# A change to a kernel

A Trainium2 kernel in Tile. Each change is traced through the code before it is run; then its result is given, and at the end why.

## The inputs

From the reference program:

~~~python
D_MODEL = 2048
BATCH = 1
SEQ = 256
DEPTH = 1
GRID_W = 64
MEM_LEN = 256
ATT_HEAD_DIM = 128
ATT_WIDTH = D_MODEL // 2
ATT_HEADS = ATT_WIDTH // ATT_HEAD_DIM
ATT_KV_HEADS = 2
Q_BLOCK = 128
ROPE_THETA = 10000.0
ML_WIDTH = D_MODEL - ATT_WIDTH
ML_HEADS = 4
ML_V_DIM = ML_WIDTH // ML_HEADS
ML_QK_DIM = ML_V_DIM // 2
ML_CHUNK = 64
MIX_WIDTH = ATT_WIDTH + ML_WIDTH
IN_SPLITS = (ATT_WIDTH, ATT_KV_HEADS * ATT_HEAD_DIM, ATT_KV_HEADS * ATT_HEAD_DIM,
             ML_HEADS * ML_QK_DIM, ML_HEADS * ML_QK_DIM, ML_WIDTH, ML_WIDTH,
             2 * ML_HEADS, 2 * ML_HEADS)
IN_TOTAL = sum(IN_SPLITS)
XA_HEADS = 4
XA_HEAD_DIM = D_MODEL // XA_HEADS
PEER_HEADS = 8
PEER_NKEYS = 128
PEER_EXPERTS = PEER_NKEYS * PEER_NKEYS
PEER_TOPK = 16
PEER_QDIM = 256
PEER_BLOCK = 128
ALPHA = (2.0 * DEPTH) ** 0.25
BETA = (8.0 * DEPTH) ** -0.25
LN_EPS = 1e-5
RMS_EPS = 1e-6
kernel_name = "hybrid_attn_mlstm_peer_encoder"
_first_inputs = setup_inputs
~~~

The reference program's inputs, by name, type and shape:

~~~text
x: float32 [1, 256, 2048]
mem: float32 [1, 256, 2048]
w_in: float32 [1, 2048, 4624]
b_igate: float32 [1, 2, 4]
b_fgate: float32 [1, 2, 4]
att_q_norm: float32 [1, 128]
att_k_norm: float32 [1, 128]
ml_norm: float32 [1, 1024]
w_out: float32 [1, 2048, 2048]
ln1_g: float32 [1, 2048]
ln1_b: float32 [1, 2048]
xa_wq: float32 [1, 2048, 2048]
xa_wk: float32 [1, 2048, 2048]
xa_wv: float32 [1, 2048, 2048]
xa_wo: float32 [1, 2048, 2048]
ln2_g: float32 [1, 2048]
ln2_b: float32 [1, 2048]
peer_wq: float32 [1, 2048, 2048]
peer_subkeys: float32 [1, 8, 2, 128, 128]
peer_u: float32 [1, 16384, 2048]
peer_v: float32 [1, 16384, 2048]
ln3_g: float32 [1, 2048]
ln3_b: float32 [1, 2048]
~~~

## The kernel

This version passes the check below. Parts that the changes do not touch are left out, as marked.

~~~python
import math
from collections import deque
from contextlib import ExitStack
import concourse.bass as bass
import concourse.tile as tile
from concourse import mybir
from concourse.masks import make_identity
# ... lines 8 to 13 stand in the diff
P = 128
T = 256
NT = 2
D = 2048
KT = D // P
ALPHA = 2.0 ** 0.25
LN_EPS = 1e-5
# ... lines 21 to 32 stand in the diff
    def dump(name, ap):
        if name in dbg:
            nc.sync.dma_start(dbg[name], ap)
    ctx = ExitStack()
    def pool(name, bufs=1, space=None, stack=ctx):
        kw = {"space": space} if space is not None else {}
        return stack.enter_context(tc.tile_pool(name=name, bufs=bufs, **kw))
    PS = bass.MemoryType.PSUM
    cp = pool("const")
    opB_p = pool("opB")
    acc_p = pool("acc")
    raw_p = pool("raw", 5)
    hi_p = pool("hi", 3)
    lo_p = pool("lo", 3)
# ... lines 47 to 49 left out
    dram = pool("dram", 1, bass.MemoryType.DRAM)
    def tp_tile(name):
        return ps_tp.tile([P, 512], F32, name=name, tag="tp")
    def ms_tile(name):
        return ps_ms.tile([P, 512], F32, name=name, tag="ms")
    def pj_tile(name):
        return ps_pj.tile([P, 512], F32, name=name, tag="pj")
    def raw_tile(name):
        return raw_p.tile([P, 2048], F32, name=name, tag="raw")
    S.preload_act_table_set("natural_log_exp_and_others")
    ident = cp.tile([P, P], F32, name="ident")
    make_identity(nc, ident)
    iota = cp.tile([P, P], F32, name="iota")
    G.iota(iota, [[1, P]], channel_multiplier=0, allow_small_or_imprecise_dtypes=True)
    eps_c = cp.tile([P, 2], F32, name="eps_c")
    G.memset(eps_c[:, 0:1], RMS_EPS)
    G.memset(eps_c[:, 1:2], LN_EPS)
    def copy_on(eng, dst, src):
        if eng == 0:
            S.copy(dst, src)
        else:
            V.tensor_copy(dst, src)
    def split(hi, lo, src):
        S.copy(hi, src)
        V.tensor_tensor(lo, src, hi.bitcast(F32), ALU.subtract)
    def rsqrt(dst, src, scale, eps_ap, tmp_pool, n, nm):
        v = tmp_pool.tile([P, n], F32, name=f"rsv_{nm}", tag=f"rsv{n}")
        t = tmp_pool.tile([P, n], F32, name=f"rst_{nm}", tag=f"rst{n}")
        V.tensor_scalar(v, src, scale, eps_ap, ALU.mult, ALU.add)
        S.activation(t, v, AF.Ln)
        S.activation(dst, t, AF.Exp, scale=-0.5)
        V.tensor_tensor(t, dst, dst, ALU.mult)
        V.tensor_tensor(t, t, v, ALU.mult)
        V.tensor_scalar(t, t, -0.5, 1.5, ALU.mult, ALU.add)
        V.tensor_tensor(dst, dst, t, ALU.mult)
    def new_op(p, nm):
        return (p.tile([P, KT, T], F32R, name=nm + "_h", tag="oph"),
                p.tile([P, KT, T], F32R, name=nm + "_l", tag="opl"))
    def op_chunk(op, src, kg, nm, parts=1):
        xs = raw_tile(f"{nm}s{kg}")[:, :1024].rearrange("p (k t) -> p k t", k=4)
        n = 4 // parts
        for i in range(parts):
            k = slice(i * n, i * n + n)
            nc.sync.dma_start(xs[:, k, :], src[kg][:, k, :])
            ko = slice(kg * 4 + i * n, kg * 4 + i * n + n)
            split(op[0][:, ko, :], op[1][:, ko, :], xs[:, k, :])
    def proj_gen(op, w, width, nm, consumer, ps_tile=None, before=None):
        ps = [(ps_tile or pj_tile)(f"{nm}_ps{t}") for t in range(NT)]
        for kg in range(4):
            if before is not None:
                before(kg)
            raw = raw_tile(f"{nm}_r{kg}").rearrange("p (k c) -> p k c", k=4)[:, :, :width]
            if before is not None and kg == 0:
                for k2 in range(4):
                    nc.scalar.dma_start(raw[:, k2, :], w[kg][:, k2, :])
            else:
                nc.sync.dma_start(raw, w[kg])
            for k2 in range(2):
                hi = hi_p.tile([P, 1024], F32R, name=f"{nm}_h{kg}{k2}", tag="hi")
                lo = lo_p.tile([P, 1024], F32R, name=f"{nm}_l{kg}{k2}", tag="lo")
                hv = hi.rearrange("p (k c) -> p k c", k=2)[:, :, :width]
                lv = lo.rearrange("p (k c) -> p k c", k=2)[:, :, :width]
                if before is not None and kg == 0:
                    for kk in range(2):
                        split(hv[:, kk, :], lv[:, kk, :], raw[:, 2 * k2 + kk, :])
                else:
                    split(hv, lv, raw[:, 2 * k2:2 * k2 + 2, :])
                for kk in range(2):
                    k = kg * 4 + k2 * 2 + kk
                    st, sp = k == 0, k == KT - 1
                    for t in range(NT):
                        s = slice(t * P, (t + 1) * P)
                        PE.matmul(ps[t][:, :width], op[0][:, k, s], hv[:, kk, :], start=st, stop=False)
                        PE.matmul(ps[t][:, :width], op[1][:, k, s], hv[:, kk, :], start=False, stop=False)
                    for t in range(NT):
                        s = slice(t * P, (t + 1) * P)
                        PE.matmul(ps[t][:, :width], op[0][:, k, s], lv[:, kk, :], start=False, stop=sp)
            if kg == 3:
                late.append(lambda: consumer(ps))
            yield
    late = deque()
    side = deque()
    def flush():
        while late:
            late.popleft()()
    def step(n, q=side, fl=True):
        if fl:
            flush()
        while n > 0 and q:
            if next(q[0], "end") == "end":
                q.popleft()
            else:
                n -= 1
    def proj(*a, n=0, **k):
        g = proj_gen(*a, **k)
        for i, _ in enumerate(g):
            step(n, fl=i < 3)
    def proj_pair(a, b, lead):
        ga, gb = proj_gen(*a), proj_gen(*b)
        for g, n in ((ga, lead), (gb, lead), (ga, 4 - lead), (gb, 4 - lead)):
            for _ in range(n):
# ... lines 151 to 156 stand in the diff
    ap_ = pool("attn", 1, None, st2)
    ap2 = pool("attn2", 2, None, st2)
    xop = new_op(opA_p, "xT")
    bgate = ap_.tile([P, 16], F32, name="bgate")
    tabc = ap_.tile([P, 2, NT, P], F32, name="tabc")
    tabs = ap_.tile([P, 2, NT, P], F32, name="tabs")
    mixop = new_op(opB_p, "mixT")
    hA = acc_p.tile([P, NT, D], F32, name="hA", tag="acc")
# ... lines 165 to 169 left out
    G.memset(mva[:, :, :, 256:257], 1.0)
    def to_hA(c0):
        def f(ps):
            for t in range(NT):
                copy_on(t, hA[:, t, c0:c0 + 512], ps[t])
        return f
    def softmax_rows(sp, p, nblk, scale, nm):
        mx = ap2x.tile([P, nblk], F32, name=f"mx{nm}", tag=f"mx{nblk}")
        ls = ap2x.tile([P, nblk], F32, name=f"ls{nm}", tag=f"ls{nblk}")
        V.tensor_reduce(mx, sp, AX.X, ALU.max)
        V.tensor_scalar(mx, mx, -scale, None, ALU.mult)
        for j in range(nblk):
            S.activation(p[:, j, :], sp[:, j, :], AF.Exp, bias=mx[:, j:j + 1], scale=scale,
# ... lines 183 to 187 left out
    def rope(parts, heads, nm):
        nh_ = len(heads)
        ss = ap_.tile([P, NT, nh_], F32, name=f"ss{nm}")
        for tt in range(NT):
# ... lines 192 to 196 left out
        rs = ap_.tile([P, NT, nh_], F32, name=f"rs{nm}")
        rsqrt(rs.rearrange("p a b -> p (a b)"), ss.rearrange("p a b -> p (a b)"),
              1.0 / P, eps_c[:, 0:1], ap_, NT * nh_, nm)
        for tt in range(NT):
            i0 = 0
            for h0, nh, w_ in parts:
                qv = hA[:, tt, h0 * P:(h0 + nh) * P].rearrange("p (h f) -> p h f", h=nh)
                V.tensor_tensor(qv, qv, rs[:, tt, i0:i0 + nh].unsqueeze(2).to_broadcast([P, nh, P]), ALU.mult)
                t1 = ap2.tile([P, 4, P], F32, name=f"rt1_{tt}{h0}", tag="rt1", bufs=1)[:, :nh]
# ... lines 206 to 218 left out
    def gqa(hps):
        def heads_T(dst, h0, nm):
            tp = tp_tile(nm)
# ... lines 222 to 229 left out
        scale = P ** -0.5
        for hp in hps:
# ... lines 232 to 236 left out
            for tt in range(NT):
                sp = ms_tile(f"gsp{hp}{tt}")
# ... lines 239 to 246 left out
            for j in range(2):
                tp = tp_tile(f"gpt{hp}{j}")
# ... lines 249 to 261 left out
    def mgates():
# ... lines 263 to 266 left out
        rows = raw_tile("gate_rows")
        li, lf, b = (rows[:4, i * 512:(i + 1) * 512].rearrange("p (a b) -> p a b", a=2) for i in range(3))
        zz = rows[:4, 1536:1536 + T]
        for dst, c0 in ((li, 0), (lf, 8)):
            tp = tp_tile(f"gtp{c0}")
# ... lines 272 to 294 left out
        tp = tp_tile("gcoltp")
# ... lines 296 to 305 left out
        G.affine_select(msk[:, 0, :], msk[:, 0, :], pattern=[[1, P]], compare_op=ALU.is_ge, fill=NEG,
                        base=0, channel_multiplier=-1)
        G.affine_select(msk[:, 1, :], msk[:, 1, :], pattern=[[-1, P]], compare_op=ALU.is_ge, fill=NEG,
                        base=0, channel_multiplier=1)
# ... lines 310 to 313 left out
    def mlstm(h):
        nM, col, sel, msk, hm, mss = (ml[k] for k in ("nM", "col", "sel", "msk", "hm", "mss"))
        qkT = ap2.tile([P, 2, T], F32, name=f"mqkT{h}", tag="mqkT")
        tp = tp_tile(f"mqkp{h}")
        for tt in range(NT):
# ... lines 319 to 322 left out
        for st in range(2):
# ... lines 324 to 329 left out
        for d in range(2):
            bc = tp_tile(f"mbc{h}{d}")
            PE.matmul(bc[:, :T], sel[:, h, :], nM[:, d, :], start=True, stop=True)
            dd = ap2.tile([P, 3, P], F32, name=f"mD{h}{d}", tag="mD")
# ... lines 334 to 344 left out
        for tt in range(NT):
            ps = []
            for d in range(2):
# ... lines 348 to 356 left out
                hv = hm[:, tt, h * 256:(h + 1) * 256]
# ... lines 358 to 364 left out
    def mlstm_out():
        hm, mss = ml["hm"], ml["mss"]
        rs = ap_.tile([P, NT, 4], F32, name="mrs")
        rsqrt(rs.rearrange("p a b -> p (a b)"), mss.rearrange("p a b -> p (a b)"),
              1.0 / 256, eps_c[:, 0:1], ap_, 8, "ml")
        for tt in range(NT):
# ... lines 371 to 374 left out
        for kp in range(4):
            tp = tp_tile(f"mltp{kp}")
# ... lines 377 to 380 left out
            sl = slice(8 + kp * 2, 10 + kp * 2)
# ... lines 382 to 385 left out
        S.activation(tmp, tmp, AF.Exp, scale=-1.0)
        S.activation(tmp, tmp, AF.Ln, bias=1.0)
# ... lines 388 to 411 left out
    def small_loads():
# ... lines 413 to 423 left out
        for w_ in range(2):
            V.tensor_tensor(tabc[:, w_], cs[:, 0], grow[:, w_].unsqueeze(1).to_broadcast([P, NT, P]), ALU.mult)
            for hf in range(2):
                dst = tabs[:, w_].rearrange("p n (g h f) -> p n g h f", g=2, h=2)
                sn = cs[:, 1].rearrange("p n (g h f) -> p n g h f", g=2, h=2)
                gr = grow[:, w_].rearrange("p (g h f) -> p g h f", g=2, h=2)
# ... lines 430 to 455 left out
    cr_ = pool("cross", 1, None, st2)
    cr2 = pool("cross2", 2, None, st2)
    ap2x = cr2
    res = acc_p.tile([P, NT, D], F32, name="res1", tag="acc")
    for tt in range(NT):
# ... lines 461 to 468 left out
    def ln_stats(bn, nm, pl):
        mv = pl.tile([P, NT, 2], F32, name=f"mv{nm}", tag="lnmv")
        rs = pl.tile([P, NT], F32, name=f"lrs{nm}", tag="lnrs")
        nb = pl.tile([P, NT], F32, name=f"lnb{nm}", tag="lnnb")
# ... lines 473 to 476 left out
        return rs, nb, mv
    def ln_to_op(op, bn, li_, nm, pl, pl2):
        rs, nb, mv = ln_stats(bn, nm, pl)
        for blk in range(4):
            c = slice(blk * 512, (blk + 1) * 512)
            S.activation(res[:, 0, c], res[:, 0, c], AF.Identity, bias=nb[:, 0:1], scale=rs[:, 0:1])
            V.tensor_scalar(res[:, 1, c], res[:, 1, c], rs[:, 1:2], nb[:, 1:2], ALU.mult, ALU.add)
            for kp in range(2):
                tp = tp_tile(f"{nm}tp{blk}{kp}")
                tm = pl2.tile([P, 2, T], F32, name=f"{nm}tm{blk}{kp}", tag="lntm")
                k0 = blk * 4 + kp * 2
                for j in range(2):
                    for tt in range(NT):
                        PE.transpose(tp[:, j * T + tt * P:j * T + (tt + 1) * P],
                                     res[:, tt, (k0 + j) * P:(k0 + j + 1) * P], ident)
                for j in range(2):
                    V.tensor_scalar(tm[:, j, :], tp[:, j * T:(j + 1) * T],
                                    lnc[:, 2 * li_, k0 + j:k0 + j + 1], lnc[:, 2 * li_ + 1, k0 + j:k0 + j + 1],
                                    ALU.mult, ALU.add)
                hv, lv = op[0][:, k0:k0 + 2, :], op[1][:, k0:k0 + 2, :]
                S.copy(hv, tm)
                V.tensor_tensor(lv, tm, hv.bitcast(F32), ALU.subtract)
    def ln_res(g_row, b_row, nm):
        gr = raw_tile(f"{nm}g")
        br = raw_tile(f"{nm}b")
        nc.sync.dma_start(gr, g_row.to_broadcast([P, D]))
        nc.sync.dma_start(br, b_row.to_broadcast([P, D]))
        for t in range(NT):
# ... lines 505 to 510 stand in the diff
    proj(*wo[3])
    flush()
    x1op = new_op(opB_p, "x1T")
    ln_to_op(x1op, bn1, 0, "l1", cr_, cr2)
    mop = new_op(opA_p, "memT")
    for kg in range(4):
        op_chunk(mop, memT, kg, "m")
    ckT = cr_.tile([P, KT, T], F32, name="ckT")
    cv = cr_.tile([P, NT, D], F32, name="cv")
    def block_T(dst, ps, nm):
        kb = cr2.tile([P, NT, 512], F32, name=f"kb{nm}", tag="kb")
        for t in range(NT):
            copy_on(t, kb[:, t, :], ps[t])
        for kp in range(2):
            tp = tp_tile(f"{nm}btp{kp}")
            for j in range(2):
                for tt in range(NT):
                    PE.transpose(tp[:, j * T + tt * P:j * T + (tt + 1) * P],
                                 kb[:, tt, (kp * 2 + j) * P:(kp * 2 + j + 1) * P], ident)
            copy_on(kp, dst[:, kp * 2:kp * 2 + 2, :], tp.rearrange("p (a b) -> p a b", a=2))
    for blk in range(4):
        proj(mop, xa_wk[blk], 512, f"wk{blk}",
             lambda ps, blk=blk: block_T(ckT[:, blk * 4:blk * 4 + 4, :], ps, f"k{blk}"))
    def c_v(blk):
        def f(ps):
            for t in range(NT):
                copy_on(t, cv[:, t, blk * 512:(blk + 1) * 512], ps[t])
# ... lines 538 to 543 left out
    def cross_head(h):
        def f(ps):
            qT = cr2.tile([P, 4, T], F32, name=f"cqT{h}", tag="cqT")
            block_T(qT, ps, f"q{h}")
            sp = ms_tile(f"csp{h}")
            for tt in range(NT):
                for k in range(4):
                    PE.matmul(sp[:, tt * T:(tt + 1) * T], qT[:, k, tt * P:(tt + 1) * P], ckT[:, h * 4 + k, :],
                              start=k == 0, stop=k == 3)
            p = cr2.tile([P, 2, T], F32, name=f"cp{h}", tag="cp")
            softmax_rows(sp.rearrange("p (a b) -> p a b", a=2), p, 2, 512 ** -0.5, f"c{h}")
            tp = tp_tile(f"cpt{h}")
            for sc in range(2):
                for tt in range(NT):
                    PE.transpose(tp[:, sc * T + tt * P:sc * T + (tt + 1) * P],
                                 p[:, tt, sc * P:(sc + 1) * P], ident)
            pT = cr2.tile([P, 2, T], F32, name=f"cpT{h}", tag="cpT")
            S.copy(pT.rearrange("p a b -> p (a b)"), tp)
            for kp in range(2):
                o = ms_tile(f"co{h}{kp}")
                for j in range(2):
                    c0 = h * 512 + (kp * 2 + j) * P
                    for sc in range(2):
                        PE.matmul(o[:, j * T:(j + 1) * T], cv[:, sc, c0:c0 + P], pT[:, sc, :],
                                  start=sc == 0, stop=sc == 1)
                sl = slice(h * 4 + kp * 2, h * 4 + kp * 2 + 2)
                split(oop[0][:, sl, :], oop[1][:, sl, :], o.rearrange("p (a b) -> p a b", a=2))
        return f
    for h in range(4):
        proj(x1op, xa_wq[h], 512, f"wq{h}", cross_head(h))
    flush()
    bn2 = cr_.tile([P, NT, 4, 6], F32, name="bn2")
    wx = [(oop, xa_wo[blk], 512, f"wx{blk}", add_res(bn2, blk)) for blk in range(4)]
    proj_pair(wx[0], wx[1], 3)
# ... lines 578 to 603 stand in the diff
        V.match_replace(scratch, vals[:, 0:8], src, -3.0e38)
        V.max(vals[:, 8:16], scratch)
        V.max_index(idx[:, 8:16], vals[:, 8:16], scratch)
    def topk1(blk, tt, sS):
        for j in range(4):
            scr = ta2.tile([P, P], F32, name=f"scr{blk}{tt}{j}", tag="scr")
            top16(tvs[tt][:, blk * 4 + j, :], tis[tt][:, blk * 4 + j, :], sS[:, j, :], scr)
            if j % 2:
                yield
    def c_pq(blk):
        def f(ps):
            qbT = raw_tile(f"pqb{blk}")
            qb = qbT[:, :1024].rearrange("p (n c) -> p n c", n=NT)
            for t in range(NT):
                copy_on(t, qb[:, t, :], ps[t])
            qT = qbT[:, 1024:].rearrange("p (k t) -> p k t", k=4)
            for kp in range(2):
                tp = tp_tile(f"pqtp{blk}{kp}")
                for j in range(2):
                    for tt in range(NT):
                        PE.transpose(tp[:, j * T + tt * P:j * T + (tt + 1) * P],
                                     qb[:, tt, (kp * 2 + j) * P:(kp * 2 + j + 1) * P], ident)
                copy_on(0, qT[:, kp * 2:kp * 2 + 2, :], tp.rearrange("p (a b) -> p a b", a=2))
            for tt in range(NT):
                sp = ms_tile(f"pss{blk}{tt}")
                for j in range(4):
                    PE.matmul(sp[:, j * P:(j + 1) * P], qT[:, j, tt * P:(tt + 1) * P], skT[:, blk * 4 + j, :],
                              start=True, stop=True)
                sS = ta2.tile([P, 4, P], F32, name=f"psS{blk}{tt}", tag="psS")
                S.copy(sS.rearrange("p a b -> p (a b)"), sp)
                side.append(topk1(blk, tt, sS))
# ... lines 635 to 650 stand in the diff
        V.tensor_copy(tf, tis[tt])
        tvv = tvs[tt].rearrange("p (h c) a -> p h c a", c=2)
        tff = tf.rearrange("p (h c) a -> p h c a", c=2)
        for hp in range(4):
            pos = ta2.tile([P, 2, 16], U32, name=f"pos{tt}{hp}", tag="pos")
            for j in range(2):
                h = hp * 2 + j
                cand = ta2.tile([P, 16, 16], F32, name=f"cand{tt}{h}", tag="cand")
                V.tensor_tensor(cand, tvv[:, h, 0, :].unsqueeze(2).to_broadcast([P, 16, 16]),
                                tvv[:, h, 1, :].unsqueeze(1).to_broadcast([P, 16, 16]), ALU.add)
                scr = ta2.tile([P, 256], F32, name=f"scc{tt}{h}", tag="scc")
                top16(bS[:, h, :], pos[:, j, :], cand.rearrange("p a b -> p (a b)"), scr)
                yield
            ab = ta2.tile([P, 2, 2, 16], U32, name=f"ab{tt}{hp}", tag="ab")
            V.tensor_scalar(ab[:, 0], pos, 4, None, ALU.logical_shift_right)
            V.tensor_scalar(ab[:, 1], pos, 15, None, ALU.bitwise_and)
            abf = ta2.tile([P, 2, 2, 16], F32, name=f"abf{tt}{hp}", tag="abf")
            V.tensor_copy(abf, ab)
            for c, dst in ((0, iF), (1, jF)):
                eq = ta2.tile([P, 32, 16], F32, name=f"eq{tt}{hp}{c}", tag="eq", bufs=1)
                V.tensor_tensor(eq, abf[:, c].rearrange("p h k -> p (h k)").unsqueeze(2).to_broadcast([P, 32, 16]),
                                iota[:, :16].unsqueeze(1).to_broadcast([P, 32, 16]), ALU.is_equal)
                for j in range(2):
                    ev = eq[:, j * 16:(j + 1) * 16, :]
                    G.tensor_tensor(ev, ev, tff[:, hp * 2 + j, c, :].unsqueeze(1).to_broadcast([P, 16, 16]),
                                    ALU.mult)
                V.tensor_reduce(dst[:, hp * 2:hp * 2 + 2, :].rearrange("p h k -> p (h k)"), eq, AX.X, ALU.add)
            yield
        mxs = ta2.tile([P, HEADS], F32, name=f"mxs{tt}", tag="mxs")
        V.tensor_copy(mxs, bS[:, :, 0])
        V.tensor_tensor(bS, bS, mxs.unsqueeze(2).to_broadcast([P, HEADS, 16]), ALU.subtract)
        S.activation(bS, bS, AF.Exp)
        V.tensor_reduce(mxs, bS, AX.X, ALU.add)
        V.reciprocal(mxs, mxs)
        V.tensor_tensor(bS, bS, mxs.unsqueeze(2).to_broadcast([P, HEADS, 16]), ALU.mult)
        tp = tp_tile(f"sltp{tt}")
        for i, src in enumerate((iF, jF, bS)):
            PE.transpose(tp[:, i * P:(i + 1) * P], src.rearrange("p h k -> p (h k)"), ident)
        V.tensor_copy(slT[:, :, tt * P:(tt + 1) * P], tp[:, :3 * P].rearrange("p (a b) -> p a b", a=3))
# ... lines 690 to 725 stand in the diff
    def lead_step(n, k):
        step(n)
        if not side and late_gates[0] < NT:
            side2.append(gates(late_gates[0]))
            late_gates[0] += 1
# ... lines 731 to 876 stand in the diff
_OUTS = [((1, 256, 2048), 'float32')]
def _rope_tables():
    import numpy as np
    t = np.arange(256)
    inv = (np.float32(10000.0) ** (-np.arange(32, dtype=np.float32) / np.float32(32))).astype(np.float32)
    ang_r = (t // 64).astype(np.float32)[:, None] * inv
# ... lines 883 to 886 left out
def _layout(inputs):
    import numpy as np
    a = {k: np.asarray(v) for k, v in inputs.items()}
    def blocks(w, width):
        return w.reshape(4, 4, P, -1, width).transpose(3, 0, 2, 1, 4)
    def cols(m):
        return m[0].T.reshape(4, 4, P, T).transpose(0, 2, 1, 3)
# ... lines 894 to 898 left out
    for n in ("ln1_g", "ln1_b"):
        r[n] = a[n]
    for n in ("xa_wq", "xa_wk", "xa_wv", "xa_wo"):
        r[n] = blocks(a[n][0], 512)
    for n in ("ln2_g", "ln2_b"):
        r[n] = a[n]
# ... lines 905 to 912 stand in the diff
    return {n: np.ascontiguousarray(v) for n, v in r.items()}
def kernel(**inputs):
    import numpy as _np
    import concourse.bacc as _bacc
    import concourse.tile as _tile
    from concourse import mybir as _mybir
# ... lines 919 to 921 left out
    for name, a in _layout(inputs).items():
        arrays[f"in_{name}_dram"] = a
        args.append(nc.dram_tensor(f"in_{name}_dram", a.shape, _mybir.dt.from_np(a.dtype), kind="ExternalInput").ap())
    for i, (shape, dtype) in enumerate(_OUTS):
        dt = _mybir.dt.from_np(_np.dtype(dtype))
        args.append(nc.dram_tensor(f"out_{i}_dram", shape, dt, kind="ExternalOutput").ap())
# ... lines 928 to 930 left out
    got = tuple(r.results[0][f"out_{i}_dram"] for i in range(len(_OUTS)))
    return got[0]
~~~

## The check

Each version is built for the chip and then run in the instruction-level simulator with its race detector on. The run must end, and the outputs must be finite and agree with the reference within bounds. A version can fail by a data race, a semaphore race, a deadlock, NaN or inf, wrong values, a read of memory that it has not written, or a refusal by the build. The simulator fills memory that was never written with NaN and refuses most reads of bytes that still belong to an earlier tile. Tile gives a tile its slot at its first write; tiles of one tag take their slots in the order in which the code first writes them, while other ready work may be reordered; a deadlock over slots is found when the kernel is built.

## Change 1, to the kernel above

~~~diff
--- before.py
+++ after.py
@@ -8,6 +8,7 @@
 F32 = mybir.dt.float32
 F32R = mybir.dt.float32r
 U32 = mybir.dt.uint32
+I32 = mybir.dt.int32
 AF = mybir.ActivationFunctionType
 ALU = mybir.AluOpType
 AX = mybir.AxisListType
@@ -21,12 +22,20 @@
 RMS_EPS = 1e-6
 NEG = -1.0e30
 HEADS = 8
-NQ = 32
-LEAD = 11
+NI = 128
+LEAD = 46
+VRATE = 1.9
+ROW = 132
+FAR = 65536.0
+BOUNDS = (0, 40, 76, 108, 128)
+CAPS = (26, 24, 21, 13)
+NC = len(CAPS)
+def chunk_of(i):
+    return max(c for c in range(NC) if BOUNDS[c] <= i)
 def body(tc, x, xT, memT, w_inA, w_inB, b_igate, b_fgate, att_q_norm, att_k_norm, ml_norm, w_out,
          ln1_g, ln1_b, xa_wq, xa_wk, xa_wv, xa_wo, ln2_g, ln2_b, lncol,
          peer_wq, subkeysT, peer_uT, peer_v, ln3_g, ln3_b, cos_t, sin_t, out,
-         dbg=None, nq=NQ):
+         dbg=None):
     nc = tc.nc
     V, S, G, PE = nc.vector, nc.scalar, nc.gpsimd, nc.tensor
     dbg = dbg or {}
@@ -151,6 +160,8 @@
                 next(g)
                 flush()
     lnc = cp.tile([P, 4, KT], F32, name="lnc")
+    acts = [[dram.tile([(BOUNDS[c + 1] - BOUNDS[c]) * P, ROW], F32, name=f"acts{c}{tt}") for tt in range(NT)]
+            for c in range(NC)]
     st1 = ExitStack()
     opA_p = pool("opA", 1, None, st1)
     st2 = ExitStack()
@@ -505,6 +516,15 @@
             G.tensor_tensor(res[:, t, :], res[:, t, :], gr, ALU.mult)
             G.tensor_tensor(res[:, t, :], res[:, t, :], br, ALU.add)
     bn1 = cr_.tile([P, NT, 4, 6], F32, name="bn1")
+    zr = cr_.tile([P, 8 * ROW], F32, name="zr")
+    G.memset(zr, 0.0)
+    for c in range(NC):
+        for tt in range(NT):
+            n = BOUNDS[c + 1] - BOUNDS[c]
+            av = acts[c][tt].rearrange("(p r) w -> p (r w)", p=P)
+            for r0 in range(0, n, 8):
+                w = min(8, n - r0) * ROW
+                nc.sync.dma_start(av[:, r0 * ROW:r0 * ROW + w], zr[:, :w])
     wo = [(mixop, w_out[blk], 512, f"wo{blk}", add_res(bn1, blk)) for blk in range(4)]
     proj_pair(wo[0], wo[1], 2)
     proj(*wo[2])
@@ -578,26 +598,36 @@
     proj(*wx[2])
     proj(*wx[3])
     flush()
-    x2op = new_op(opB_p, "x2T")
+    x2hl = opB_p.tile([P, KT, 2, T], F32R, name="x2T", tag="x2")
+    x2op = (x2hl[:, :, 0, :], x2hl[:, :, 1, :])
     ln_to_op(x2op, bn2, 1, "l2", cr_, cr2)
-    dump("x2_h", x2op[0].bitcast(F32))
-    dump("x2_l", x2op[1].bitcast(F32))
     st2.close()
     st1.close()
     stU = ExitStack()
-    ghp = pool("gh", min(LEAD, nq), None, stU)
+    big_p = pool("big", 6, None, stU)
     sm_ = pool("small", 1, None, stU)
     gd = dram.tile([P, 16, P, 16], F32, name="gate_dram")
+    def big_tile(name):
+        return big_p.tile([P, 2048], F32, name=name, tag="big")
+    idx = [sm_.tile([P, NI], U32, name=f"idx{t}") for t in range(NT)]
+    flag = sm_.tile([P, 1], I32, name="flag")
     stA = ExitStack()
     ta = pool("topA", 1, None, stA)
     ta2 = pool("topA2", 2, None, stA)
-    toh = pool("toh", 10, None, stA)
-    stgp = pool("stg", 2, None, stA)
+    toh = pool("toh", 2, None, stA)
     skT = raw_tile("skT").rearrange("p (h k) -> p h k", h=16)
     nc.sync.dma_start(skT, subkeysT)
     slT = ta.tile([P, 3, T], F32, name="slT")
     tvs = [ta.tile([P, 16, 16], F32, name=f"tv{t}") for t in range(NT)]
     tis = [ta.tile([P, 16, 16], U32, name=f"ti{t}") for t in range(NT)]
+    before_m = ta.tile([P, P], F32, name="before_m")
+    ones_m = ta.tile([P, P], F32, name="ones_m")
+    zero_m = ta.tile([P, P], F32, name="zero_m")
+    G.memset(before_m, 1.0)
+    G.affine_select(before_m, before_m, pattern=[[1, P]], compare_op=ALU.is_gt, fill=0.0,
+                    base=0, channel_multiplier=-1)
+    G.memset(ones_m, 1.0)
+    G.memset(zero_m, 0.0)
     def top16(vals, idx, src, scratch):
         V.max(vals[:, 0:8], src)
         V.max_index(idx[:, 0:8], vals[:, 0:8], src)
@@ -635,16 +665,33 @@
         return f
     for blk in range(4):
         proj(x2op, peer_wq[blk], 512, f"pq{blk}", c_pq(blk), n=1)
-    ghs = {}
-    def Ugen(q):
-        def done(h):
-            g = ghp.tile([P, NT, 512], F32, name=f"gh{q}", tag="gh")
-            for t in range(NT):
-                S.activation(g[:, t, :], h[t], AF.Gelu)
-            ghs[q] = g
-            if q == nq - 1:
-                tc.keep_in_program_order(S.preload_act_table_set("natural_log_exp_and_others"))
-        return proj_gen(x2op, peer_uT[q], 512, f"u{q}", done, ps_tile=pj_tile if q < LEAD else ms_tile)
+    hs = {}
+    def Ugen(i, ps_tile):
+        raw = raw_tile(f"u_r{i}").rearrange("p (k e) -> p k e", k=KT)
+        nc.sync.dma_start(raw, peer_uT[i])
+        ps = ps_tile(f"u_ps{i}")
+        for kh in range(2):
+            hi = hi_p.tile([P, 1024], F32R, name=f"u_h{i}{kh}", tag="hi")
+            lo = lo_p.tile([P, 1024], F32R, name=f"u_l{i}{kh}", tag="lo")
+            hv = hi.rearrange("p (k e) -> p k e", k=8)
+            lv = lo.rearrange("p (k e) -> p k e", k=8)
+            split(hv, lv, raw[:, kh * 8:kh * 8 + 8, :])
+            for kk in range(8):
+                k = kh * 8 + kk
+                PE.matmul(ps, hv[:, kk, :], x2hl[:, k].rearrange("p a t -> p (a t)"), start=k == 0, stop=False)
+                PE.matmul(ps[:, :T], lv[:, kk, :], x2hl[:, k, 0, :], start=False, stop=k == KT - 1)
+            if kh == 1:
+                def done():
+                    if i % 8 == 0:
+                        hs[i // 8] = big_tile(f"h{i // 8}").rearrange("p (i t) -> p i t", i=8)
+                    h = hs[i // 8][:, i % 8, :]
+                    S.copy(h, ps[:, T:])
+                    V.tensor_tensor(h, h, ps[:, :T], ALU.add)
+                    S.activation(h, h, AF.Gelu)
+                    if i == NI - 1:
+                        tc.keep_in_program_order(S.preload_act_table_set("natural_log_exp_and_others"))
+                late.append(done)
+            yield
     def topk2(tt):
         iF, jF, bS = (ta2.tile([P, HEADS, 16], F32, name=f"{n}{tt}", tag=n) for n in ("iF", "jF", "bS"))
         tf = ta2.tile([P, 16, 16], F32, name=f"tf{tt}", tag="tf", bufs=1)
@@ -690,36 +737,61 @@
         yield
     def gates(tt):
         pend = deque()
+        cnt = ta.tile([P, P], F32, name=f"cnt{tt}")
         def finish():
-            tch, t4, stg, ohs = pend.popleft()
+            tch, t4, stg, ohj, ohi = pend.popleft()
             gp = (tp_tile if t4 % 2 else ms_tile)(f"gp{tch}_{t4}")
-            for t1, (ohj, ohi) in enumerate(ohs):
-                PE.matmul(gp[:, t1 * P:(t1 + 1) * P], ohj, ohi, start=True, stop=True)
+            for t1 in range(4):
+                PE.matmul(gp[:, t1 * P:(t1 + 1) * P], ohj[:, t1, :], ohi[:, t1, :], start=True, stop=True)
             S.copy(stg[:, :, t4 * 4:(t4 + 1) * 4].rearrange("p i t -> p t i"),
                    gp.rearrange("p (t i) -> p t i", t=4))
             if t4 == 3:
                 nc.sync.dma_start(gd[:, tch], stg)
+                s8 = toh.tile([P, P, 8], F32, name=f"s8{tch}", tag="s8", bufs=1)
+                G.tensor_tensor(s8, stg[:, :, 0:8], stg[:, :, 8:16], ALU.add)
+                G.tensor_tensor(s8[:, :, 0:4], s8[:, :, 0:4], s8[:, :, 4:8], ALU.add)
+                G.tensor_tensor(s8[:, :, 0:2], s8[:, :, 0:2], s8[:, :, 2:4], ALU.add)
+                if tch % 8 == 0:
+                    G.tensor_tensor(cnt, s8[:, :, 0], s8[:, :, 1], ALU.add)
+                else:
+                    G.tensor_tensor(s8[:, :, 0], s8[:, :, 0], s8[:, :, 1], ALU.add)
+                    G.tensor_tensor(cnt, cnt, s8[:, :, 0], ALU.add)
         for tch in range(tt * 8, tt * 8 + 8):
-            stg = stgp.tile([P, P, 16], F32, name=f"stg{tch}", tag="stg")
+            stg = raw_tile(f"stg{tch}").rearrange("p (i t) -> p i t", t=16)
             for t4 in range(4):
-                ohs = []
-                for t1 in range(4):
-                    t = tch * 16 + t4 * 4 + t1
-                    ohj = toh.tile([P, P], F32, name=f"ohj{t}", tag="ohj")
-                    ohi = toh.tile([P, P], F32, name=f"ohi{t}", tag="ohi")
-                    V.tensor_scalar(ohj, iota, slT[:, 1, t:t + 1], slT[:, 2, t:t + 1], ALU.is_equal, ALU.mult)
-                    if t1 % 2:
-                        S.activation(ohi, iota, AF.Abs, bias=slT[:, 0, t:t + 1], scale=-1.0)
-                        S.activation(ohi, ohi, AF.Relu, bias=1.0, scale=-1.0)
-                    else:
-                        V.tensor_scalar(ohi, iota, slT[:, 0, t:t + 1], None, ALU.is_equal)
-                    ohs.append((ohj, ohi))
-                pend.append((tch, t4, stg, ohs))
+                t0 = tch * 16 + t4 * 4
+                ohj = toh.tile([P, 4, P], F32, name=f"ohj{t0}", tag="ohj")
+                ohi = toh.tile([P, 4, P], F32, name=f"ohi{t0}", tag="ohi")
+                io4 = iota.unsqueeze(1).to_broadcast([P, 4, P])
+                for dst, w in ((ohj, 1), (ohi, 0)):
+                    V.tensor_tensor(dst, io4, slT[:, w, t0:t0 + 4].unsqueeze(2).to_broadcast([P, 4, P]), ALU.is_equal)
+                G.tensor_tensor(ohj, ohj, slT[:, 2, t0:t0 + 4].unsqueeze(2).to_broadcast([P, 4, P]), ALU.mult)
+                pend.append((tch, t4, stg, ohj, ohi))
                 if len(pend) > 1:
                     finish()
                 yield
         while pend:
             finish()
+        V.tensor_scalar(cnt, cnt, 0.0, None, ALU.is_gt)
+        pp = tp_tile(f"pos{tt}")
+        PE.matmul(pp[:, 0:P], before_m, cnt, start=True, stop=True)
+        PE.matmul(pp[:, P:2 * P], ones_m, cnt, start=True, stop=True)
+        tot = ta.tile([P, 3, P], F32, name=f"tot{tt}")
+        V.tensor_copy(tot[:, 0:2, :], pp[:, :2 * P].rearrange("p (a b) -> p a b", a=2))
+        for c, (lo_, hi_) in enumerate(zip(BOUNDS, BOUNDS[1:])):
+            V.tensor_tensor_scan(tot[:, 2, lo_:hi_], tot[:, 1, lo_:hi_], zero_m[:, lo_:hi_], 0.0, ALU.add, ALU.add)
+            V.tensor_scalar(over[:, tt * NC + c:tt * NC + c + 1], tot[:, 2, hi_ - 1:hi_], CAPS[c] * P + 0.5, None,
+                            ALU.is_gt)
+        V.tensor_tensor(tot[:, 0, :], tot[:, 0, :], tot[:, 2, :], ALU.add)
+        V.tensor_tensor(tot[:, 0, :], tot[:, 0, :], tot[:, 1, :], ALU.subtract)
+        V.tensor_scalar(cnt, cnt, -FAR, FAR, ALU.mult, ALU.add)
+        V.tensor_tensor(tot[:, 0, :], tot[:, 0, :], cnt, ALU.add)
+        V.tensor_copy(idx[tt], tot[:, 0, :])
+        if tt == NT - 1:
+            V.tensor_reduce(over[:, 2 * NC:2 * NC + 1], over[:, :2 * NC], AX.X, ALU.max)
+            V.tensor_copy(flag, over[:, 2 * NC:2 * NC + 1])
+        yield
+    over = ta.tile([P, 2 * NC + 1], F32, name="over")
     side2 = deque()
     late.append(lambda: side.append(topk2(0)))
     late_gates = [0]
@@ -731,146 +803,156 @@
             if late_gates[0] < NT:
                 side.append(topk2(late_gates[0]))
         step(k, side2)
-    for q in range(min(LEAD, nq)):
-        if q == min(LEAD, nq) - 2:
+    for i in range(LEAD):
+        if i == LEAD - 8:
             ln_res(ln2_g, ln2_b, "l2r")
-        for i, _ in enumerate(Ugen(q)):
-            lead_step(1, 2 if q < 5 else 4)
+        for _ in Ugen(i, pj_tile):
+            lead_step(1, 1)
+    flush()
     while side or side2:
         lead_step(1, 2)
-    dump("slT", slT)
     stA.close()
     stV = ExitStack()
-    gp_ = pool("gate", 2, None, stV)
-    aop = pool("aop", 2, None, stV)
-    atp = pool("at", 2, None, stV)
+    rowp = pool("rows", 4, None, stV)
+    arp = pool("ar", 2, None, stV)
+    ahp = pool("ah", 2, None, stV)
     Gt = {}
-    am = {}
-    def Agen(q):
-        if q % 2 == 0:
-            gg = gp_.tile([P, 16, 8, 16], F32, name=f"G{q}", tag="G")
-            nc.sync.dma_start(gg, gd[:, :, q * 4:q * 4 + 8, :])
+    def Arow(i):
+        if i % 8 == 0:
+            gg = raw_tile(f"G{i // 8}").rearrange("p (c i t) -> p c i t", c=16, i=8)
+            nc.sync.dma_start(gg, gd[:, :, i:i + 8, :])
             Gt[0] = gg
-        gg = Gt[0]
-        ah = aop.tile([P, 4, T], F32R, name=f"ah{q}", tag="ah")
-        al = aop.tile([P, 4, T], F32R, name=f"al{q}", tag="al")
-        for b in range(2):
-            tp = tp_tile(f"ta{q}_{b}")
-            for a in range(2):
-                for t in range(NT):
-                    PE.transpose(tp[:, a * T + t * P:a * T + (t + 1) * P],
-                                 ghs[q][:, t, (2 * b + a) * P:(2 * b + a + 1) * P], ident)
-            at = atp.tile([P, 2, T], F32, name=f"at{q}_{b}", tag="at")
-            i0 = (q % 2) * 4 + 2 * b
-            for a in range(2):
-                V.tensor_tensor(at[:, a, :].rearrange("p (c t) -> p c t", c=16),
-                                tp[:, a * T:(a + 1) * T].rearrange("p (c t) -> p c t", c=16),
-                                gg[:, :, i0 + a, :], ALU.mult)
-            sl = slice(2 * b, 2 * b + 2)
-            S.copy(ah[:, sl, :], at)
-            V.tensor_tensor(al[:, sl, :], at, ah[:, sl, :].bitcast(F32), ALU.subtract)
-        am[q] = (ah, al)
-        ghs.pop(q)
-    def Vhalf(q, half):
-        free = q >= nq - LEAD and half == 1
-        o = [[(ms_tile if free and t == 0 else pj_tile)(f"o{t}{c}_{q}{half}") for c in range(2)] for t in range(NT)]
-        ah, al = am[q]
-        for ip in range(2):
-            v = raw_tile(f"v{q}_{half}_{ip}").rearrange("p (i d) -> p i d", i=2)
-            nc.sync.dma_start(v, peer_v[q, half, ip])
-            for ii in range(2):
-                a = ip * 2 + ii
-                vh = hi_p.tile([P, 1024], F32R, name=f"vh{q}{half}{a}", tag="hi")
-                vl = lo_p.tile([P, 1024], F32R, name=f"vl{q}{half}{a}", tag="lo")
-                S.copy(vh, v[:, ii, :])
-                V.tensor_tensor(vl, v[:, ii, :], vh.bitcast(F32), ALU.subtract)
-                st, sp = a == 0, a == 3
-                for t in range(NT):
-                    s = slice(t * P, (t + 1) * P)
-                    for c in range(2):
-                        dd = slice(c * 512, (c + 1) * 512)
-                        PE.matmul(o[t][c], ah[:, a, s], vh[:, dd], start=st, stop=False)
-                        PE.matmul(o[t][c], al[:, a, s], vh[:, dd], start=False, stop=False)
-                for t in range(NT):
-                    s = slice(t * P, (t + 1) * P)
-                    for c in range(2):
-                        dd = slice(c * 512, (c + 1) * 512)
-                        PE.matmul(o[t][c], ah[:, a, s], vl[:, dd], start=False, stop=sp)
-        for t in range(NT):
-            for c in range(2):
-                dd = slice(half * 1024 + c * 512, half * 1024 + (c + 1) * 512)
-                if q == 0:
-                    V.scalar_tensor_tensor(res[:, t, dd], res[:, t, dd], ALPHA, o[t][c], ALU.mult, ALU.add)
-                else:
-                    V.tensor_tensor(res[:, t, dd], res[:, t, dd], o[t][c], ALU.add)
-                if q == nq - 1:
-                    V.bn_stats(bn3[:, t, half * 2 + c, :], res[:, t, dd])
-    def Vlast(q):
-        ah, al = am[q]
-        o = [[(ms_tile if t == 0 else pj_tile)(f"o{t}{c}_last") for c in range(2)] for t in range(NT)]
-        spare = gp_.tile([P, 2, 1024], F32R, name="vspare", tag="G")
-        hl = []
-        for ip in range(2):
-            v = raw_tile(f"v{q}_1_{ip}").rearrange("p (i d) -> p i d", i=2)
-            nc.sync.dma_start(v, peer_v[q, 1, ip])
-            for ii in range(2):
-                if not hl:
-                    vh, vl = spare[:, 0, :], spare[:, 1, :]
-                else:
-                    vh = hi_p.tile([P, 1024], F32R, name=f"vhl{ip}{ii}", tag="hi")
-                    vl = lo_p.tile([P, 1024], F32R, name=f"vll{ip}{ii}", tag="lo")
-                split(vh, vl, v[:, ii, :])
-                hl.append((vh, vl))
-        order = [(a, c) for a in range(2) for c in range(2)] + [(a, c) for c in range(2) for a in (2, 3)]
-        for t in range(NT):
-            s = slice(t * P, (t + 1) * P)
-            for a, c in order:
-                vh, vl = hl[a]
-                dd = slice(c * 512, (c + 1) * 512)
-                for i, (l, r) in enumerate(((ah, vh), (al, vh), (ah, vl))):
-                    tc.keep_in_program_order(PE.matmul(o[t][c], l[:, a, s], r[:, dd], start=a == 0 and i == 0,
-                                                       stop=a == 3 and i == 2))
-            for c in range(2):
-                dd = slice(1024 + c * 512, 1024 + (c + 1) * 512)
-                V.tensor_tensor(res[:, t, dd], res[:, t, dd], o[t][c], ALU.add)
-                V.bn_stats(bn3[:, t, 2 + c, :], res[:, t, dd])
-            ln_out(t)
-    def ln_out(t):
-        mv = sm_.tile([P, 2], F32, name=f"mvo{t}")
-        rs = sm_.tile([P, 1], F32, name=f"rso{t}")
-        nb = sm_.tile([P, 1], F32, name=f"nbo{t}")
+        r = rowp.tile([P, NT, ROW], F32, name=f"row{i}", tag="row")
+        G.iota(r[:, :, P:P + 1].bitcast(I32), [[0, NT], [0, 1]], base=i * P, channel_multiplier=1)
+        V.tensor_tensor(r[:, :, :P].rearrange("p n (c t) -> p n c t", c=8),
+                        hs[i // 8][:, i % 8, :].rearrange("p (n c t) -> p n c t", n=NT, c=8),
+                        Gt[0][:, :, i % 8, :].rearrange("p (n c) t -> p n c t", n=NT), ALU.mult)
+        c = chunk_of(i)
+        for tt in range(NT):
+            G.indirect_dma_start(out=acts[c][tt], out_offset=bass.IndirectOffsetOnAxis(ap=idx[tt][:, i:i + 1], axis=0),
+                                 in_=r[:, tt, :], in_offset=None,
+                                 bounds_check=(BOUNDS[c + 1] - BOUNDS[c]) * P - 1, oob_is_err=False)
+        if i % 8 == 7:
+            hs.pop(i // 8)
+    bn3 = sm_.tile([P, NT, 4, 6], F32, name="bn3")
+    def Vtiles(c, tt, g0, g1, nm, o, tile_=None):
+        n = g1 - g0
+        for s0 in range(0, n, 4):
+            w = min(4, n - s0)
+            ar = arp.tile([P, 4, ROW], F32, name=f"ar{nm}{s0}", tag="ar")[:, :w]
+            r0 = (g0 + s0) * P
+            nc.sync.dma_start(ar, acts[c][tt][r0:r0 + w * P, :].rearrange("(g p) w -> p g w", p=P))
+            ah = ahp.tile([P, 4, P], F32R, name=f"ah{nm}{s0}", tag="ah")
+            al = ahp.tile([P, 4, P], F32R, name=f"al{nm}{s0}", tag="al")
+            split(ah[:, :w], al[:, :w], ar[:, :, :P])
+            for a in range(w):
+                v = big_tile(f"v{nm}{s0}{a}")
+                G.indirect_dma_start(out=v, out_offset=None, in_=peer_v,
+                                     in_offset=bass.IndirectOffsetOnAxis(ap=ar[:, a, P:P + 1].bitcast(U32), axis=0),
+                                     bounds_check=NI * P - 1, oob_is_err=False)
+                st, sp = s0 + a == 0, s0 + a == n - 1
+                for half in range(2):
+                    vh = hi_p.tile([P, 1024], F32R, name=f"vh{nm}{s0}{a}{half}", tag="hi")
+                    vl = lo_p.tile([P, 1024], F32R, name=f"vl{nm}{s0}{a}{half}", tag="lo")
+                    split(vh, vl, v[:, half * 1024:(half + 1) * 1024])
+                    for cc in range(2):
+                        dd = slice(cc * 512, (cc + 1) * 512)
+                        PE.matmul(o[half * 2 + cc], ah[:, a], vh[:, dd], start=st, stop=False)
+                        PE.matmul(o[half * 2 + cc], al[:, a], vh[:, dd], start=False, stop=False)
+                    for cc in range(2):
+                        dd = slice(cc * 512, (cc + 1) * 512)
+                        PE.matmul(o[half * 2 + cc], ah[:, a], vl[:, dd], start=False, stop=sp)
+                    yield
+    def add_out(tt, o, first, stats):
+        for cc in range(4):
+            dd = slice(cc * 512, (cc + 1) * 512)
+            if first:
+                V.scalar_tensor_tensor(res[:, tt, dd], res[:, tt, dd], ALPHA, o[cc], ALU.mult, ALU.add)
+            else:
+                V.tensor_tensor(res[:, tt, dd], res[:, tt, dd], o[cc], ALU.add)
+            if stats:
+                V.bn_stats(bn3[:, tt, cc, :], res[:, tt, dd])
+    def Vgen():
+        for c in range(NC):
+            for tt in range(NT):
+                o = [pj_tile(f"o{c}{tt}{cc}") for cc in range(4)]
+                yield c
+                for _ in Vtiles(c, tt, 0, CAPS[c], f"{c}{tt}_", o):
+                    yield c
+                add_out(tt, o, c == 0, c == NC - 1)
+                if c == NC - 1:
+                    ln_out(tt, "m")
+    def ln_out(t, nm):
+        mv = sm_.tile([P, 2], F32, name=f"mvo{nm}{t}")
+        rs = sm_.tile([P, 1], F32, name=f"rso{nm}{t}")
+        nb = sm_.tile([P, 1], F32, name=f"nbo{nm}{t}")
+        if "g" not in l3:
+            l3["g"], l3["b"] = raw_tile("l3g"), raw_tile("l3b")
+            nc.sync.dma_start(l3["g"], ln3_g.to_broadcast([P, D]))
+            nc.sync.dma_start(l3["b"], ln3_b.to_broadcast([P, D]))
+        gr, br = l3["g"], l3["b"]
+        y = raw_tile(f"y{nm}{t}")
         V.bn_aggr(mv, bn3[:, t])
-        rsqrt(rs, mv[:, 1:2], 1.0, eps_c[:, 1:2], sm_, 1, f"o{t}")
+        rsqrt(rs, mv[:, 1:2], 1.0, eps_c[:, 1:2], sm_, 1, f"o{nm}{t}")
         V.scalar_tensor_tensor(nb, mv[:, 0:1], -1.0, rs, ALU.mult, ALU.mult)
         for blk in range(4):
             c = slice(blk * 512, (blk + 1) * 512)
             r = res[:, t, c]
             if blk > 1 - t:
-                V.scalar_tensor_tensor(r, r, mv[:, 0:1], gr[:, c], ALU.subtract, ALU.mult)
-                V.scalar_tensor_tensor(r, r, rs, br[:, c], ALU.mult, ALU.add)
+                V.scalar_tensor_tensor(y[:, c], r, mv[:, 0:1], gr[:, c], ALU.subtract, ALU.mult)
+                V.scalar_tensor_tensor(y[:, c], y[:, c], rs, br[:, c], ALU.mult, ALU.add)
             else:
-                S.activation(r, r, AF.Identity, bias=nb, scale=rs)
-                G.tensor_tensor(r, r, gr[:, c], ALU.mult)
-                G.tensor_tensor(r, r, br[:, c], ALU.add)
-            nc.sync.dma_start(out[0, t * P:(t + 1) * P, c], r)
-    bn3 = sm_.tile([P, NT, 4, 6], F32, name="bn3")
-    for q in range(nq):
-        ug = Ugen(q + LEAD) if q + LEAD < nq else iter(())
-        if q == 0:
-            Agen(q)
-        for half in range(2):
-            if half == 1 and q + 1 < nq:
-                Agen(q + 1)
-            if q == nq - 1 and half == 1:
-                gr, br = raw_tile("l3g"), raw_tile("l3b")
-                nc.sync.dma_start(gr, ln3_g.to_broadcast([P, D]))
-                nc.sync.dma_start(br, ln3_b.to_broadcast([P, D]))
-                Vlast(q)
-            else:
-                Vhalf(q, half)
-            next(ug, None)
-            next(ug, None)
-        flush()
+                S.activation(y[:, c], r, AF.Identity, bias=nb, scale=rs)
+                G.tensor_tensor(y[:, c], y[:, c], gr[:, c], ALU.mult)
+                G.tensor_tensor(y[:, c], y[:, c], br[:, c], ALU.add)
+            nc.sync.dma_start(out[0, t * P:(t + 1) * P, c], y[:, c])
+    l3 = {}
+    vg = Vgen()
+    ready = [-1]
+    done_a = [0]
+    waiting = [None]
+    def a_step(n, upto):
+        while n > 0 and done_a[0] < upto:
+            Arow(done_a[0])
+            done_a[0] += 1
+            n -= 1
+        while ready[0] + 1 < NC and done_a[0] >= BOUNDS[ready[0] + 2]:
+            ready[0] += 1
+    def v_step(n):
+        while n > 0:
+            if waiting[0] is not None and waiting[0] > ready[0]:
+                return
+            got = next(vg, "end")
+            if got == "end":
+                return
+            waiting[0] = got
+            n -= 1
+    credit = 0.0
+    for i in range(LEAD, NI):
+        for _ in Ugen(i, ms_tile):
+            flush()
+            a_step(2, i)
+            credit = min(credit + VRATE, 8.0)
+            n = int(credit)
+            v_step(n)
+            credit -= n
+    flush()
+    while done_a[0] < NI:
+        a_step(1, NI)
+        v_step(1)
+    v_step(10 ** 6)
+    more = nc.values_load(flag[0:1, 0:1], min_val=0, max_val=1)
+    with tc.If(more > 0):
+        l3.clear()
+        for c in range(NC):
+            for tt in range(NT):
+                if BOUNDS[c + 1] - BOUNDS[c] > CAPS[c]:
+                    o = [pj_tile(f"x{c}{tt}{cc}") for cc in range(4)]
+                    for _ in Vtiles(c, tt, CAPS[c], BOUNDS[c + 1] - BOUNDS[c], f"x{c}{tt}_", o):
+                        pass
+                    add_out(tt, o, False, c == NC - 1)
+        for tt in range(NT):
+            ln_out(tt, "x")
     stV.close()
     stU.close()
     ctx.close()
@@ -905,8 +987,8 @@
     r["lncol"] = np.stack([a[n].reshape(KT, P).T for n in ("ln1_g", "ln1_b", "ln2_g", "ln2_b")], 1)
     r["peer_wq"] = blocks(a["peer_wq"][0], 512)
     r["subkeysT"] = a["peer_subkeys"][0].reshape(16, P, P).transpose(2, 0, 1)
-    r["peer_uT"] = a["peer_u"][0].reshape(NQ, 512, 4, 4, P).transpose(0, 2, 4, 3, 1)
-    r["peer_v"] = a["peer_v"][0].reshape(NQ, 2, 2, P, 2, 1024).transpose(0, 4, 1, 3, 2, 5)
+    r["peer_uT"] = a["peer_u"][0].reshape(NI, P, KT, P).transpose(0, 3, 2, 1)
+    r["peer_v"] = a["peer_v"][0]
     for n in ("ln3_g", "ln3_b"):
         r[n] = a[n]
     r["cos"], r["sin"] = _rope_tables()
~~~

### Trace

1. The hunks in order.
 - Constants: `NQ` goes; `NI=128`, `LEAD=46`, `BOUNDS`, `CAPS` and `ROW=132` come in.
 - Eight DRAM tiles `acts{c}{tt}`.
 - `zr` `[P, 8*ROW]` F32 in `cr_`, memset and copied into `acts`.
 - `x2hl`, one tile with the new tag `x2` in `opB_p`, replaces the `oph`/`opl` pair for x2.
 - `big_p` (6 x 8 KiB) replaces `ghp`; `idx`, `flag` and three mask tiles are added; `toh` goes to 2 buffers; `stg` moves to the `raw` tag.
 - `Ugen` is per expert row, output `[j, t]` in one bank.
 - `gates` adds counts, prefix sums and `over`.
 - The V phase scatters and gathers rows; a conditional tail follows.
 - `_layout` changes `peer_uT` and `peer_v`.

2. Layouts. `reshape(NI, P, KT, P).transpose(0, 3, 2, 1)` gives `[i, d, k, j]`, and `raw` is viewed as `p (k e)` with k=16, e=128, which is 2048 elements. `hv[:, kk, :]` is `[d, j]` and the moving operand is `[d, 512]` (hi then lo of x2). `ps` is `[j, 512]`, one 2 KiB bank. The first matmul, k=0, has `start=True` over all 512 columns. Columns `T:` never see `stop=True`; the Trainium skill's PSUM page says the last flag has no effect on hardware, so the numbers stand. `done` adds the two halves: xh·uh + xh·ul + xl·uh. Closed.

3. Positions. `affine_select` with value m−k, `is_gt`, leaves `before_m[k,m]=1` for k<m, so `pp[:, 0:P]` is the exclusive count down the partitions. `ones_m` gives column totals. The scan runs within each chunk, and adding it then subtracting the column total gives chunk-exclusive offsets. For i=0, j=0 the position is 0; for i=40 the scan restarts at 0 and goes to `acts[1]`. Where `cnt` is 0 the index gains 65536, beyond `n*P-1` (5119 for chunk 0), so the row is skipped. Valid indices are unique inside one scatter. Closed.

4. Could unwritten `acts` rows be read? The zero fill covers n rows per partition: n=40 takes r0=0,8,16,24,32; n=36 ends with w=4*132. All rows are covered. A zero row gives expert index 0 with coefficient 0, a harmless gather of row 0. `r[:, :, P+1:]` has columns 129 to 131, which the iota and the multiply do not write, yet the scatter sends `r[:, tt, :]` whole. The printed code writes `:P` by `V.tensor_tensor` and `P:P+1` by `G.iota`; nothing writes 129..131. So the scatter of i=0 reads three never-written words per token block in its `rowp` slot. The slot is fresh space of a pool opened after `stA.close()`. This is a candidate failure at run time, met only if the build finishes.

5. Space comes before any run, so the two moved allocations are added up. Is there room for `zr` in the cross phase? Per partition, bytes:
 - `raw` 5*8192 = 40960; `hi` 3*4096 = 12288; `lo` 12288; `acc` 2*2048*4 = 16384.
 - `opB` `oph`+`opl` 2*16*256*4 = 32768; `opA` the same, 32768. Running total 147456.
 - `ckT` 16384 and `cv` 16384: 180224.
 - `cross2`, 2 buffers each: `kb` 8192, `lntm` 4096, `cqT` 8192, `cp` 4096, `cpT` 4096: 28672, giving 208896.
 - const: `ident` 512, `iota` 512, `eps_c` 8, `lnc` 256: 210184.
 The Trainium skill's SBUF page gives about 208 KiB usable, 212992 bytes. Before the change 2808 bytes remain, less small statistics tiles. `zr` takes 8*132*4 = 4224. The total is 214408, over by 1416. Tiles on left-out lines could only add.

6. Does `x2` share the old x1 slots? `tag="x2"` differs from `oph` and `opl`, and without `offset=` slots are shared only within a tag. `opB_p` stays open to the end and holds mixT and x1T under the old tags. So `opB` needs 32768 + 16*2*256*4 = 65536. The cross phase then needs 214408 + 32768 = 247176 bytes, far over.

7. Test of the same count in the selection phase:
 - const 1288, `raw`+`hi`+`lo`+`acc` 81920, `opB` 65536: 148744.
 - `big` 49152: 197896. `idx` 1024 and `flag` 4: 198924.
 - `topA`: `slT` 3072, `tvs` 2048, `tis` 2048, masks 1536, `cnt` 1024, `tot` 3072, `over` 36: 12836, giving 211760.
 - `topA2`: `scr` 1024, `psS` 4096, `iF`/`jF`/`bS` 3072, `tf` 1024, `pos` 256, `cand` 2048, `scc` 2048, `ab` 512, `abf` 512, `eq` 2048, `mxs` 64: 16704, giving 228464.
 - `toh`: `ohj` 4096, `ohi` 4096, `s8` 4096: 240752.
 This also exceeds 212992. With a 32768-byte `opB` it would be 207984 and fit, so the new tag alone breaks this phase.

8. Is the way of counting sound against the passing code? Its selection phase: 1288 + 81920 + 32768 + `gh` 11*4096 = 45056, making 161032; `topA` 7168; `topA2` 16704; `toh` 10*2*512 = 10240; `stg` 16384. The sum is 211528, just under 212992. The count agrees with a kernel that passes and was filled to the limit.

9. Could the slots of `oph`/`opl` be handed over after x1's last reader? Slots are assigned per tag at first write from that tag's `bufs`. A space released by one tag to another inside an open pool is not described, so this is the one uncertainty in the space finding.

10. Remaining places, briefly. PSUM: `o` takes four `pj` tiles per (c, tt) and the U rows then use `ms_tile`; the PSUM pool sizes are on left-out lines. The conditional tail reloads `l3` and adds only the rows beyond `CAPS`, `res` still holding the pre-normalisation sum because `ln_out` writes `y`. `v_step` holds back a chunk's tiles until `ready` reaches it. These close.

11. Ranking. The build meets space first: opB doubled by `tag="x2"` exceeds the partition in both phases, and `zr` alone exceeds it in the cross phase. Behind it stands the unwritten tail of `row` in the scatter, a read of memory never written, which would surface if slots turned out to be reusable across tags. The forecast is a refusal by the build for lack of SBUF space.

Verdict before the run: the build refuses it (chance of passing: 10 in 100).

### Result

The version was refused by the build.

~~~text
ValueError: Not enough space for pool "attn" with 31.84375 kb per partition, max_allocated=0 in MemoryType.SB. There was 30.5625 kb per partition left
  Pool allocated at kernel.py:48
  line 1011, in kernel: body(tc, *args)
  line 958, in body: ctx.close()
~~~

## Trying a fix

Step 6 found it: `tag="x2"` gives `opB` a third slot of 32 KiB beside `oph` and `opl`, so `attn` finds 30.5625 of its 31.84375 kb. Step 5 found the same excess in `zr`. One shared tag and a `raw` tile mend both.

~~~diff
--- before.py
+++ after.py
@@ -93,6 +93,6 @@
         V.tensor_tensor(dst, dst, t, ALU.mult)
     def new_op(p, nm):
-        return (p.tile([P, KT, T], F32R, name=nm + "_h", tag="oph"),
-                p.tile([P, KT, T], F32R, name=nm + "_l", tag="opl"))
+        hl = p.tile([P, 2, KT, T], F32R, name=nm, tag="op")
+        return hl[:, 0, :, :], hl[:, 1, :, :]
     def op_chunk(op, src, kg, nm, parts=1):
         xs = raw_tile(f"{nm}s{kg}")[:, :1024].rearrange("p (k t) -> p k t", k=4)
@@ -517,5 +517,5 @@
             G.tensor_tensor(res[:, t, :], res[:, t, :], br, ALU.add)
     bn1 = cr_.tile([P, NT, 4, 6], F32, name="bn1")
-    zr = cr_.tile([P, 8 * ROW], F32, name="zr")
+    zr = raw_tile("zr")[:, :8 * ROW]
     G.memset(zr, 0.0)
     for c in range(NC):
@@ -599,5 +599,5 @@
     proj(*wx[3])
     flush()
-    x2hl = opB_p.tile([P, KT, 2, T], F32R, name="x2T", tag="x2")
+    x2hl = opB_p.tile([P, KT, 2, T], F32R, name="x2T", tag="op")
     x2op = (x2hl[:, :, 0, :], x2hl[:, :, 1, :])
     ln_to_op(x2op, bn2, 1, "l2", cr_, cr2)
~~~

All operands of `opB` now share one slot of 32768 bytes, which returns 32 KiB to `attn`, the cross phase and the selection phase. `zr` borrows a `raw` slot until its copies end. Left-out lines may hold more tiles or use the operands otherwise. The larger risk is the hidden fault of step 4: columns 129 to 131 of `row` are scattered without having been written. Chance of passing: 30 in 100.

The patched version read memory that it had not written, or went out of bounds.

~~~text
RuntimeError: Attempt to read data for sbuf tensor row0_9904 (id: 1449) accessed memory that's potentially conflicting with
  - slT_5701 (line 620, 
~~~

### A second try, on top of the first

The build now finishes, so the space fault of the first try is gone and the one it hid shows. The message is a read of `row0` that meets bytes still belonging to `slT`. For i=0, `Arow` writes columns 0 to 127 of each token block by the multiply and column 128 by `G.iota`. `ROW` is 132, and `G.indirect_dma_start` reads `r[:, tt, :]` whole, so columns 129 to 131 of both blocks are read without a write. `rowp` opens after `stA.close()`, and its slot lies over `slT` of the closed `topA`. The change brought in both `ROW` and this scatter. This repair writes those three columns in every new `row` tile. Doing so at the producer keeps the scattered row as wide as the row of `acts`, which narrowing the source would not. The printed readers of `ar` stay inside what their loads write.

~~~diff
--- before.py
+++ after.py
@@ -824,4 +824,5 @@
             Gt[0] = gg
         r = rowp.tile([P, NT, ROW], F32, name=f"row{i}", tag="row")
+        G.memset(r[:, :, P + 1:], 0.0)
         G.iota(r[:, :, P:P + 1].bitcast(I32), [[0, NT], [0, 1]], base=i * P, channel_multiplier=1)
         V.tensor_tensor(r[:, :, :P].rearrange("p n (c t) -> p n c t", c=8),
~~~

The memset, iota and multiply together now write all 132 columns of both blocks before either scatter reads them, so no byte of `slT` remains under the read. The memset adds no tile and no space, and touches no column that the others write. The remaining risk lies in later code that has not run yet: indirect DMAs through `acts`, the gather of `peer_v`, and the conditional tail with its register load. Chance of passing: 70 in 100.

The patched version passed the check.

The pass confirms the written tail for the check; the patched version was not run on a chip, and whether the conditional tail ran is not shown. The first try cures the space fault that stopped the build. The memset of the second try only quiets the check, since no printed line uses the padding in a result. The first try also called the excess of step 5 the same one, but that count is of the cross phase, and no message reports it. The shared tag makes the high and low halves of an operand give up their space together, in `opA` too, and `zr` borrows a `raw` slot. Moving `zr` was not tested alone. Nothing of the change is dropped.

## Why change 1 failed

The deciding rule is Tile's own: without `offset=`, slots are shared only within a tag, and a pool reserves the slots of all its tags for as long as it is open. Before the change mixT and x1T, and x2 after them, took the `oph` and `opl` slots in turn, so their separate lifetimes cost no extra bytes. `opB` is open from before `attn` to the end, so a tag first written late still shrinks that earlier phase.

The runs showed a second rule. A new tile does not inherit written data from the space it lands on, and a DMA out of an SBUF tile reads the whole of its source, padding included. Before the change there was no `row` tile and no padded row to scatter. The printed code takes only columns 0 to 128 out of `ar`, so the padding carries no result; the check still refuses the read.

On a chip. The build refuses this version, so no program exists and nothing reaches a chip.

The trace in hindsight. Steps 6 and 9 decided the build. The trace added up the cross and selection phases only; the build stopped sooner, at `attn`, whose size rests on left-out tiles. The result settles the doubt of step 9: the tags of one pool are all reserved.

Step 4's unwritten columns were borne out by the second run: the space was not fresh but had belonged to `slT`. The patched version writes them with a memset. Step 10 closed PSUM although its pool sizes are left out; the last run met no fault there.

To carry over. When a tile in a long-lived pool gets a new tag, add its full bytes to that pool and total every phase that overlaps the pool, earlier ones included, before relying on the old slot being free. Before a DMA sends a padded row, write every column that its source takes.
